# A change to a kernel

A Trainium2 kernel in Tile. Each change is traced through the code before it is run; then its result is given, and at the end why.

## The inputs

From the reference program:

~~~python
D_MODEL = 1024
BATCH = 1
SEQ = 512
DEPTH = 2
D_BRANCH = 512
M_HEADS = 4
M_HEAD_DIM = D_BRANCH // M_HEADS
M_CHUNK = 64
M_CONV = 4
R_BLOCKS = 8
R_BLOCK_DIM = D_BRANCH // R_BLOCKS
R_CONV = 4
R_C = 8.0
A_HEADS = 8
A_HEAD_DIM = D_BRANCH // A_HEADS
IDX_HEADS = 8
IDX_DIM = 64
TOPK_MAX = 256
Q_BLOCK = 128
ROPE_THETA = 10000.0
D_FF = 3 * D_MODEL
FFN_CONV = 3
EPS = 1e-6
IN_SPLITS = (
    2 * D_BRANCH,
    D_BRANCH,
    D_BRANCH,
    M_HEADS,
    M_HEADS,
    D_BRANCH,
    D_BRANCH,
    D_BRANCH,
    D_BRANCH,
    D_BRANCH,
    IDX_HEADS * IDX_DIM,
    IDX_DIM,
    IDX_HEADS,
    3 * D_MODEL,
)
N_IN = sum(IN_SPLITS)
CHUNK = 64
D_RWKV = D_MODEL // 2
HEAD_SIZE = 64
N_HEADS = D_RWKV // HEAD_SIZE
D_DECAY_LORA = max(32, int(round(1.8 * D_MODEL ** 0.5 / 32)) * 32)
D_AAA_LORA = max(32, int(round(1.8 * D_MODEL ** 0.5 / 32)) * 32)
D_MV_LORA = max(32, int(round(0.7 * D_MODEL ** 0.5 / 32)) * 32)
D_POOL = D_MODEL // 2
N_MOD = 6 * D_MODEL
def setup_inputs(seed=0):
    out = dict(first_inputs(seed))
    for name, value in second_inputs(seed + 1).items():
        if name != "x":
            out[name + "_2"] = value
    return out
def setup_inputs(seed=0):
    import zlib
    import numpy as np
    out = dict(_drawn_inputs(seed))
    spreads = {}
    factors = {'mlstm_conv_b': 5.5,
     'mlstm_i_bias': 64.0,
     'mlstm_norm': 5.305,
     'rglru_b_a': 44.713,
     'rglru_b_x': 23.775,
     'ffn_conv_b': 3.239,
     'norm_final': 2.729,
     'v_down_2': 2.987,
     'mu_v_2': 7.021,
     'w_up_2': 8.0,
     'a0_2': 8.0,
     'v0_2': 64.0,
     'v_up_2': 2.956,
     'k_k_2': 15.22,
     'k_a_2': 4.192,
     'lnx_g_2': 10.987,
     'lnx_b_2': 60.595,
     'pool_scale_2': 9.388,
     'norm_ffn': 4.118,
     'norm2_g_2': 3.491}
    for name, (base, spread) in spreads.items():
        noise = np.random.default_rng([zlib.crc32(name.encode()), seed]).standard_normal(out[name].shape)
        drawn = base * np.exp(spread * noise) if base else spread * noise
        out[name] = __import__('jax').numpy.asarray(drawn.astype(out[name].dtype))
    for name, factor in factors.items():
        out[name] = (out[name] * factor).astype(out[name].dtype)
    return out
~~~

## The kernel

This version passes the check below. Parts that the changes do not touch are left out, as marked.

~~~python
from contextlib import ExitStack, contextmanager
import ml_dtypes
import numpy as np
import concourse.bass as bass
import concourse.tile as tile
from concourse import mybir
from concourse._compat import with_exitstack
F32 = mybir.dt.float32
BF16 = mybir.dt.bfloat16
F32R = mybir.dt.float32r
I32 = mybir.dt.int32
ACTF = mybir.ActivationFunctionType
# ... lines 13 to 26 left out
RWC = 64
PW = (2, 4, 8, 16)
EXP_HALF = 0.6065306597126334
# ... lines 30 to 61 left out
UNITS = weight_units()
# ... lines 63 to 129 left out
def pack(inp):
    inp = {k: np.asarray(v) for k, v in inp.items()}
    W = {}
# ... lines 133 to 264 left out
def kernel_body(ctx: ExitStack, tc: tile.TileContext, aps: dict, out: bass.AP, taps=None, stop=None,
                           start=None):
    nc = tc.nc
    V, A, G, T = nc.vector, nc.scalar, nc.gpsimd, nc.tensor
# ... lines 269 to 287 left out
    def U(name, tag, shape=(128, 512), dt=F32):
        return cur[tag][0].tile(list(shape), dt, name=name, tag="u" + tag)
    def SM(name, n, bufs=4):
        return sp.tile([128, n], F32, name=name, tag=name, bufs=bufs)
    def MX(name, tag="lin", banks=1):
        return cur[tag][0].tile([128, banks * 512], F32, name=name, tag="p" + tag)
# ... lines 294 to 324 left out
    def C(n, lo=0, hi=None):
        k, a, b = CST[n]
        return cst[k][:, a + lo:(b if hi is None else a + hi)]
# ... lines 328 to 332 left out
    def split(src, nm, tag, scale=1.0, ltag=None):
# ... lines 334 to 343 left out
    def wunit(key, g, tag=None, sub=None):
        sub = sub or V.tensor_tensor
        i = UIDX[key, g]
        _, _, kt, n = UNITS[i]
# ... lines 348 to 368 left out
    later = []
# ... lines 370 to 385 left out
        for _ in lin_steps(*a, **k):
# ... lines 387 to 464 left out
        yield from lin_steps(key, 4, hs, ev, first=first, fine=fine)
# ... lines 466 to 471 left out
    def rsqrt(v, n, nm):
        y = SM(nm + "y", n)
        t = SM(nm + "t", n)
        V.tensor_scalar(y.bitcast(I32), v.bitcast(I32), -0.5, float(0x5F3759DF), op0=ALU.mult, op1=ALU.add)
        for _ in range(3):
            V.tensor_mul(t, y, y)
            V.scalar_tensor_tensor(t, t, -0.5, v, op0=ALU.mult, op1=ALU.mult)
            V.scalar_tensor_tensor(y, t, 1.5, y, op0=ALU.add, op1=ALU.mult)
        return y
    def square(k, sl=ALL, g=None, last=False):
        for acc, sc in ((sums[0], 1.0),) + (((sums[1], g[:, k:k + 1]),) if g is not None else ()):
# ... lines 483 to 485 left out
            sq = U("sq", "v")
            A.activation(sq[:, sl], x[k][:, sl], ACTF.Square, scale=sc)
            if not last and (k < 4 or acc is sums[0] and k < 7 and sl is HALVES[1]):
                G.tensor_tensor(acc[:, sl], acc[:, sl], sq[:, sl], op=ALU.add)
            else:
                V.tensor_add(acc[:, sl], acc[:, sl], sq[:, sl])
    def bcast(r, dst, sl):
# ... lines 493 to 495 left out
        R = MX("R", first_of("pb", "ch", "nm"))
        T.matmul(R[:, sl], C("ones"), dg, start=True, stop=True)
        A.copy(dst[:, sl], R[:, sl])
    def rms_finish(sl, twice=False):
        ms = MX("ms", first_of("pb", "ch", "nm"))
        with behind() if newest else ExitStack():
            for t in range(4 if twice else 2):
                o = sl.start + t % 2 * 128
                mm = T.matmul(ms[:, t:t + 1], sums[t // 2][:, o:o + 128], C("ones", 0, 1), start=True, stop=True)
        newest[:] = [mm.ins]
        n = 4 if twice else 2
        v = SM("rmsv", 4, 2)[:, :n]
# ... lines 508 to 511 left out
        r = rsqrt(v, n, "rms")
# ... lines 513 to 519 left out
    def normed(g, shift=None):
        hs = [(U("hH", "h", dt=F32R), U("hL", "h", dt=F32R)) for _ in range(KD)]
        def half(sl):
            for k in range(KD):
# ... lines 524 to 526 left out
                if shift is None:
                    A.copy(H, h)
                    if k in (1, 3, 5):
                        G.tensor_tensor(L, h, H.bitcast(F32), op=ALU.subtract)
                    else:
                        given[:] = [V.tensor_sub(L, h, H.bitcast(F32)).ins]
                else:
                    A.activation(H, h, ACTF.Identity, bias=shift[:, k:k + 1], scale=1.0)
                    V.scalar_tensor_tensor(L, h, shift[:, k:k + 1], H.bitcast(F32), op0=ALU.add, op1=ALU.subtract)
# ... lines 536 to 539 left out
    def norm_halves(name, l):
# ... lines 541 to 551 left out
        def one():
            later.extend([[D1, lambda: next(st[0])], [D2, spread]])
        def other():
            run_later()
            later.extend([[d3, lambda: next(st[1])], [d4, spread2]])
        return one, other
    def gain_shift(name, l):
# ... lines 559 to 566 left out
        gn = SM("gn", 8, 1)
        V.tensor_mul(gn, gains[l][:, 0:8], VC("nfin"))
        return gn, mods[l][:, 0:8]
    def taps_conv(ps, taps_w, bias, nt, tag="v"):
        y = U("cv", tag)
        A.activation(y, ps, ACTF.Identity, bias=bias, scale=taps_w[nt - 1])
# ... lines 573 to 575 left out
    def both(*gens):
        gens = [iter(g_) for g_ in gens]
        while gens:
# ... lines 579 to 582 left out
    def together(*gens):
        for _ in both(*gens):
            pass
    def lent(gen, n):
        for _ in range(n):
# ... lines 588 to 590 left out
    def merge(*a, **k):
        for _ in merge_steps(*a, **k):
            pass
    def merge_steps(key_g, key_b, l, hs, ys, merged, tag, ytag, fine=0, done=None, bank="lin"):
        yhl = [split(y, "y", ytag, sc) for y, sc in ys]
        gt = []
        def evg(m, ps):
            t = U("gt", tag)
            A.activation(t, ps, ACTF.Tanh, scale=0.5)
            gt.append(t)
        def evb(m, ps):
# ... lines 602 to 605 left out
            else:
                t = U("mt", tag)
                i = V.scalar_tensor_tensor(t, gt[m], 1.0, ps, op0=ALU.add, op1=ALU.mult)
                G.tensor_tensor(merged[m], merged[m], t, op=ALU.add)
# ... lines 610 to 613 left out
        for _ in range(8):
            for st in sg, sb:
                while not next(st):
# ... lines 617 to 620 left out
    def rope_tables():
# ... lines 622 to 627 left out
        V.tensor_scalar(ang, ang, C("inv"), None, op0=ALU.mult)
# ... lines 629 to 636 left out
        for dst, ph in ((S2, 0.0), (C2, 0.25)):
            k = U("kk", "t")
            V.tensor_scalar(k, ang, float(np.float32(1 / two_pi)), ph, op0=ALU.mult, op1=ALU.add)
            V.tensor_scalar(k, k, MAGIC, None, op0=ALU.add)
            V.tensor_scalar(k, k, MAGIC, None, op0=ALU.subtract)
# ... lines 642 to 649 left out
    def rope_sines():
        for dst, r in angles:
            A.activation(dst, r, ACTF.Sin)
        V.tensor_scalar(CS["s"], CS["s"], C("sgn"), None, op0=ALU.mult)
    def rope(q, n, o, ps=None):
# ... lines 655 to 658 left out
        G.tensor_tensor(sw[:n], sw[:n], CS["s"][:n], op=ALU.mult)
        G.tensor_tensor(o[:n], o[:n], sw[:n], op=ALU.add)
        return r
    def rope_ev(lst, nm, tag):
        def ev(m, ps):
            q = U("rq", "t")
            A.copy(q, ps)
# ... lines 666 to 669 left out
    def dsa_mask(j, qi, kid, wcol, masks):
        wd = 128 * (j + 1)
        acc = U("sc", "sc")
        for h in range(8):
            e, p = h % 2, h // 2
            ps = MX("is", "pb")
            qe = qi[p][e]
            for i, t in enumerate(kid):
                T.matmul(ps[:, :wd], qe[:, j * 128:j * 128 + 128], t[:, :wd], start=(i == 0), stop=(i == 1))
            rl = U("rl", "rl")
            A.activation(rl[:, :wd], ps[:, :wd], ACTF.Relu, scale=64 ** -0.5 * 8 ** -0.5)
# ... lines 681 to 686 left out
        V.tensor_add(acc[:, wd - 128:wd], acc[:, wd - 128:wd], C("dmask"))
        for r in range(TOPK // 8):
            m8 = SM("m8", 8)
# ... lines 690 to 694 left out
    def dsa_attend(j, q, k, v, mk, yc):
        wd = 128 * (j + 1)
        pv = MX("pv", "pv")
        lgs, pts = {}, {}
        def logits(p):
            (qh, ql), (kh, kl) = q[p], k[p]
            at = MX("at", "a2", 2)
            pss = [at[:, e * 512:e * 512 + 512] for e in range(2)]
            for i, (q_, k_) in enumerate(((qh, kh), (ql, kh), (qh, kl))):
                for e, ps in enumerate(pss):
                    r = slice(64 * e, 64 * e + 64)
                    T.matmul(ps[:, :wd], q_[r, j * 128:j * 128 + 128], k_[r, :wd], start=(i == 0), stop=(i == 2))
            return pss
        def softmax(h, ps):
            lg = lgs[h] = U("lg", "t")
            mrow = SM("mrow", 1, 8)
            V.tensor_tensor_reduce(out=lg[:, :wd], in0=ps[:, :wd], in1=mk, scale=64 ** -0.5, scalar=-3e38,
                                   op0=ALU.add, op1=ALU.max, accum_out=mrow)
            nm = SM("nmrow", 1, 8)
            V.tensor_scalar(nm, mrow, -1.0, None, op0=ALU.mult)
            sm = SM("srow", 1, 8)
            A.activation(lg[:, :wd], lg[:, :wd], ACTF.Exp, bias=nm, accum_out=sm)
            rs = SM("rrow", 1, 8)
            V.reciprocal(rs, sm)
            A.activation(lg[:, :wd], lg[:, :wd], ACTF.Copy, scale=rs)
        def transposed(h):
            tp = MX("tp", "pb")
            for i in range(j + 1):
                T.transpose(tp[:, i * 128:i * 128 + 128], lgs[h][:, i * 128:i * 128 + 128], ident)
            pts[h] = U("pt", "t")
            A.copy(pts[h][:, :wd], tp[:, :wd])
        def values(p):
            for i in range(j + 1):
                for h in (2 * p, 2 * p + 1):
                    r = slice(64 * (h % 2), 64 * (h % 2) + 64)
                    T.matmul(pv[r, p * 128:p * 128 + 128], v[i][:, h * 64:h * 64 + 64],
# ... lines 731 to 744 left out
        for p in range(4):
            A.copy(yc[p][:, j * 128:j * 128 + 128], pv[:, p * 128:p * 128 + 128])
    def dsa(q, k, v, masks, yc):
        for j in range(4):
            while j not in masks:
                yield
            yield from dsa_attend(j, q, k, v, masks[j], yc)
    def mgates(smt, l, out):
# ... lines 753 to 756 left out
        G.memset(T1, 0.0)
        V.tensor_copy(pick[r], ident[r, 64:68])
        af = U("af", "rl")
        A.activation(af[r], smt[rf], ACTF.Abs, bias=ifb[rf], scale=1.0)
        A.activation(af[r], af[r], ACTF.Exp, scale=-1.0)
        yield
        A.activation(af[r], af[r], ACTF.Ln, bias=1.0)
        ls = U("ls", "rl")
        V.tensor_scalar(ls[r], smt[rf], ifb[rf], 0.0, op0=ALU.add, op1=ALU.min)
        yield
        V.tensor_scalar(T1[r], smt[r], ifb[r], None, op0=ALU.add)
# ... lines 768 to 771 left out
        V.tensor_tensor_scan(g[r], C("ones")[r, 0:1].to_broadcast([4, S]), ls[r], 0.0, op0=ALU.mult, op1=ALU.add)
# ... lines 773 to 775 left out
        V.tensor_tensor_scan(m[r], ls[r], T1[r], 0.0, op0=ALU.add, op1=ALU.max)
# ... lines 777 to 780 left out
        A.activation(T1[rf], m[r], ACTF.Exp, scale=-1.0)
        yield
        Gt = [U("GtH", "t", dt=F32R), U("GtL", "fd", dt=F32R)]
        A.copy(Gt[0][r], ls[r])
# ... lines 785 to 788 left out
    def mlstm(T1, Gt, q, k, v, mo, ya):
        r = slice(64, 68)
        tp = MX("tc", "pb")
        for t in range(4):
            T.transpose(tp[:, t * 128:t * 128 + 128], T1[:, t * 128:t * 128 + 128], ident)
        col = SM("mcol", 4 * 36, 1).rearrange("p (t c) -> p t c", t=4)
        A.copy(col, tp.rearrange("p (t c) -> p t c", t=4)[:, :, 64:100])
        rest = iter(())
        for h in range(4):
            gb = MX("gb", "pb")
            for i, t in enumerate(Gt):
                T.matmul(gb, pick[r, h:h + 1].to_broadcast([4, 128]), t[r], start=(i == 0), stop=(i == 1))
            gs = U("gs", "t")
            A.copy(gs, gb)
            md = U("md", "t")
            V.tensor_add(md.rearrange("p (t c) -> p t c", t=4), gs.rearrange("p (t c) -> p t c", t=4),
                         C("cmask").unsqueeze(1).to_broadcast([128, 4, 128]))
            P = []
            for i in range(4):
                D = U("D", "t")
                A.activation(D[:, i * 128:i * 128 + 128], md[:, i * 128:i * 128 + 128], ACTF.Exp, bias=col[:, i, h:h + 1])
                if i < 3:
                    A.activation(D[:, i * 128 + 128:], gs[:, i * 128 + 128:], ACTF.Exp, bias=col[:, i, h:h + 1])
                sp_ = MX("sp", "pb")
                T.matmul(sp_[:, i * 128:], k[h][:, i * 128:i * 128 + 128], q[h][:, i * 128:], start=True, stop=True)
# ... lines 814 to 819 left out
            st = SM("bst", 24, 2).rearrange("p (t c) -> p t c", t=4)
            mv = SM("bmv", 8, 2).rearrange("p (t c) -> p t c", t=4)
            for j in range(4):
                o = MX("o", "pb")
                for i in range(j + 1):
                    T.matmul(o[:, :129], P[i][:, j * 128:j * 128 + 128], v[i][:, h, :], start=(i == 0), stop=(i == j))
                A.copy(num[:, j, :], o[:, :129])
# ... lines 827 to 829 left out
            dn = SM("dn", 4, 2)
            V.scalar_tensor_tensor(dn, num[:, :, 128], -1.0, num[:, :, 128], op0=ALU.mult, op1=ALU.max)
            V.tensor_tensor(dn, dn, col[:, :, 32 + h], op=ALU.max)
            rd = SM("rd", 4, 2)
            V.reciprocal(rd, dn)
            vv = SM("vv", 4, 2)
# ... lines 836 to 838 left out
            rs = rsqrt(vv, 4, "mrs")
            V.tensor_mul(rd, rd, rs)
            yield
            def give(h, num, mv, rd):
                for j in range(4):
                    V.tensor_scalar(num[:, j, :128], num[:, j, :128], mv[:, j, 0:1], rd[:, j:j + 1], op0=ALU.subtract,
                                    op1=ALU.mult)
                for _ in range(3):
                    yield
                yt = MX("yt", "pb")
                for j in range(4):
                    T.transpose(yt[:, j * 128:j * 128 + 128], num[:, j, :128], ident)
# ... lines 851 to 853 left out
        for _ in rest:
            yield
        yield
    def rglru(l, xc, gl):
# ... lines 858 to 860 left out
        spl, t0, hb = tmp[:, 0:4], tmp[:, 4:8], tmp[:, 8:16]
        lam = VC("lam", l)
        A.activation(t0, lam, ACTF.Abs)
        A.activation(t0, t0, ACTF.Exp, scale=-1.0)
        A.activation(t0, t0, ACTF.Ln, bias=1.0)
        V.tensor_scalar(spl, lam, -1.0, 0.0, op0=ALU.mult, op1=ALU.max)
        V.tensor_add(spl, spl, t0)
        V.tensor_scalar(spl, spl, 2.0, None, op0=ALU.mult)
        V.tensor_scalar(hb[:, 0:4], VC("rba", l), 0.5, None, op0=ALU.mult)
        V.tensor_scalar(hb[:, 4:8], VC("rbx", l), 0.5, None, op0=ALU.mult)
# ... lines 871 to 878 left out
        for i in range(4):
            tr.append(U("tr", "t"))
            ti = U("ti", "t")
            for nm, t, c in (("wa", tr[i], i), ("wx", ti, 4 + i)):
                ps = MX("rps", "pb")
                T.matmul(ps, wax[nm][:, i * 128:i * 128 + 128], xc[i], start=True, stop=True)
                A.activation(t, ps, ACTF.Tanh, bias=hb[:, c:c + 1], scale=0.5)
            dec.append(U("dec", "fm"))
            A.activation(dec[i], tr[i], ACTF.Exp, bias=ns[:, i:i + 1], scale=ns[:, i:i + 1])
            A.activation(tr[i], tr[i], ACTF.Tanh, bias=spl[:, i:i + 1], scale=spl[:, i:i + 1])
            V.scalar_tensor_tensor(xc[i], ti, 1.0, xc[i], op0=ALU.add, op1=ALU.mult)
            yield
        for i in range(4):
            A.activation(tr[i], tr[i], ACTF.Sqrt, scale=0.25)
# ... lines 893 to 897 left out
    def ffn(l, hs, chunks, names, glu, upd, nxt):
        gs = [{} for _ in chunks]
# ... lines 900 to 938 left out
    def mix1(l):
# ... lines 940 to 943 left out
        tap(f"h{l}", [h for h, _ in hs])
        v = []
        def ev_v(t, ps):
            vt = U("v", "fd")
            A.copy(vt, ps)
# ... lines 949 to 953 left out
        lin_fm(("sm", l), 1, hs, lambda m, ps: A.copy(smt, ps))
        wcol = SM("wcol", 48, 1).rearrange("p (t c) -> p t c", t=4)
        def columns():
            tp = MX("wt")
            for t in range(4):
                T.transpose(tp[:, t * 128:t * 128 + 128], smt[:, t * 128:t * 128 + 128], ident)
            A.copy(wcol, tp.rearrange("p (t c) -> p t c", t=4)[:, :, 64:76])
        soon.append(columns)
        kf = U("kf", "t")
        rope(smt, 64, kf)
        kid = []
        qi, q, k = [], [], []
        masks = {0: C("dmask")}
        roped = []
        def ev_qi(m, ps):
            rq = U("rq", "t")
            A.copy(rq, ps)
            roped.append(U("qo", "t"))
            i = rope(rq, 128, roped[m], ps)
            if m:
                with tc.issue_after(i.ins):
                    if m == 1:
                        A.dma_start(kf[64:128], kf[0:64])
                        kid.extend(split(kf, "k", "fd"))
                    heads(m - 1)
        def heads(m):
            o = roped[m]
            qi.append([])
            for e in range(2):
                t = U("qe", "fm", dt=F32R)
                high, low = slice(64 * e, 64 * e + 64), slice(64 - 64 * e, 128 - 64 * e)
                A.copy(t[high], o[high])
                V.tensor_sub(t[low], o[high], t[high].bitcast(F32))
                qi[m].append(t)
        def chosen(pace):
            n = 0
            for _ in range(4):
                yield
            for j in (1, 2, 3):
                for _ in dsa_mask(j, qi, kid, wcol, masks):
                    yield
                    n += 100 - pace[j - 1]
                    while n >= pace[j - 1]:
# ... lines 997 to 1006 left out
        yc = [U("yc", "fd") for _ in range(4)]
        cw, cb = VC("cw", l), VC("cb", l)
        qk, mv, mo = [], [], []
        def ev_qk(m, ps):
            y = taps_conv(ps, [cw[:, t * 8 + m:t * 8 + m + 1] for t in range(4)], cb[:, m:m + 1], 4)
            s = x[m]
            A.activation(s, y, ACTF.Tanh, scale=0.5)
            V.scalar_tensor_tensor(s, s, 1.0, y, op0=ALU.add, op1=ALU.mult)
            qk.append(s)
        def ev_mv(t, ps):
            vt = U("mv", "fm", (128, 4, 129))
            A.copy(vt[:, :, :128], ps.rearrange("p (h d) -> p h d", h=4))
            G.memset(vt[:, :, 128:129], 1.0)
            mv.append(vt)
        def ev_mo(m, ps):
            t = U("mo", "fm")
            A.activation(t, ps, ACTF.Tanh, scale=0.5)
# ... lines 1024 to 1031 left out
        def gates():
            while 3 not in masks:
# ... lines 1034 to 1036 left out
        for _ in lent(dense, 6):
# ... lines 1038 to 1045 left out
        def ev_rg(m, ps):
            gl.append(U("rg", "fd"))
            A.copy(gl[m], ps)
# ... lines 1049 to 1058 left out
        mnh = SM("mnh", 4, 1)
# ... lines 1060 to 1092 left out
    def final_norm(g):
        def half(sl):
            for k in range(KD):
                A.activation(x[k][:, sl], x[k][:, sl], ACTF.Copy, scale=g[:, k:k + 1])
                E = G if sl is HALVES[0] or k % 3 == 2 else V
# ... lines 1098 to 1105 left out
    def ada_begin():
        csilu[:] = [U("csilu", "cs") for _ in range(2)]
        for i, t in enumerate(csilu):
            nc.sync.dma_start(t, bass.AP(tensor=aps["c"].tensor, offset=aps["c"].offset + i * 512, ap=[[0, 128], [1, 512]]))
            ct = U("ctanh", "ada")
            A.activation(ct, t, ACTF.Tanh, scale=0.5)
            V.scalar_tensor_tensor(t, ct, 1.0, t, op0=ALU.add, op1=ALU.mult)
            G.tensor_scalar(t, t, 0.5, None, op0=ALU.mult)
    def ada_part(after):
# ... lines 1115 to 1117 left out
        sm = SM("adah", 2)
        with tc.issue_after(after):
            for i, t in enumerate(csilu):
                w = U("adaw", "ada")
                nc.sync.dma_start(w, aps["ada"][l, g, :, i * 512:i * 512 + 512])
                V.tensor_tensor_reduce(out=w, in0=w, in1=t, scale=1.0, scalar=0.0, op0=ALU.mult, op1=ALU.add,
# ... lines 1124 to 1126 left out
            if g == 47:
                for i, n in enumerate(("n1", "n2")):
# ... lines 1129 to 1141 left out
    def mix2(l):
# ... lines 1143 to 1147 left out
        om = SM("om", 15, 1)
        hb = SM("h2b", 12, 1)
        with tc.issue_after(settled[0]):
            V.tensor_scalar(om, mu, -1.0, 1.0, op0=ALU.mult, op1=ALU.add)
            for i, n in enumerate(("w0", "a0", "v0")):
                V.tensor_scalar(hb[:, 4 * i:4 * i + 4], VC(n, l), 0.5, None, op0=ALU.mult)
        def shift(y_, ps, c):
            A.activation(y_, ps, ACTF.Identity, bias=0.0, scale=om[:, c:c + 1])
# ... lines 1156 to 1161 left out
        ss, rr, kf = [], [], []
# ... lines 1163 to 1167 left out
        A.activation(ss[0][0:64], ss[0][0:64], ACTF.Tanh)
        for i in (1, 2):
            n = 128 if i == 1 else 96
            A.activation(ss[i][:n], ss[i][:n], ACTF.Tanh, scale=0.5)
            V.tensor_scalar(ss[i][:n], ss[i][:n], 0.5, 0.5, op0=ALU.mult, op1=ALU.add)
        rows = {"wup": ("wa2", 0, 64), "aup": ("wa2", 64, 128), "vup": ("gv", 96, 128)}
        def lora(nm, src, i, tag="T2"):
            ps = MX("lo", tag)
            n, lo, hi = rows[nm]
            T.matmul(ps, wsm[n][lo:hi, i * 128:i * 128 + 128], src[lo:hi], start=True, stop=True)
# ... lines 1178 to 1181 left out
            nc.sync.dma_start(xd[k], x[k])
        rw = Rwkv(l, ss, rr, kf, vf, y, lora, hb)
        def preps(p):
            while len(kf) <= p:
                yield
            yield from rw.prep(p)
            while len(rr) <= p:
                yield
            rw.prep_r(p)
        def kr():
            banks = ("lin", "lin", "T2")
            yield from lin_steps(("2k", l), 4, hs, shift_ev(kf, 4, "kf", "f"), tag=banks, fine=2)
            yield from lin_steps(("2r", l), 4, hs, shift_ev(rr, 0, "rr", "f"), tag=banks, fine=2)
        together(kr(), *[preps(p) for p in range(4)])
        def ev_vf(m, ps):
            t = U("vs", "v")
            A.activation(vf[m], ps, ACTF.Identity, bias=0.0, scale=om[:, 8 + m:9 + m])
# ... lines 1199 to 1205 stand in the diff
            z = U("yb2", "f")
            A.copy(z, ps)
            yb.append(z)
            later.append([20, lambda: pool(g)])
        def pool(g):
            win, z = PW[g], yb[g]
            cs = U("cs", "v")
            V.tensor_tensor_scan(cs, C("ones")[:, 0:1].to_broadcast([128, S]), z, 0.0, op0=ALU.mult, op1=ALU.add)
            d = U("d", "v")
            V.tensor_mul(d[:, :win], cs[:, :win], C("invc", g * 16, g * 16 + win))
            V.tensor_sub(d[:, win:], cs[:, win:], cs[:, :S - win])
            V.tensor_sub(d[:, :win], d[:, :win], z[:, :win])
            V.scalar_tensor_tensor(d[:, win:], d[:, win:], 1.0 / win, z[:, win:], op0=ALU.mult, op1=ALU.subtract)
            def project():
                p2 = MX("p2")
                T.matmul(p2, pwt[:, g * 128:g * 128 + 128], d, start=True, stop=True)
                A.copy(z, p2)
                pooled.append(z)
            later.insert(0, [14, project])
# ... lines 1225 to 1227 left out
        def ev_g1(m, ps):
            gt1.append(U("gt1", "bk%d" % (m // 4)))
            A.activation(gt1[m], ps, ACTF.Tanh, scale=0.5)
        def ev_b1(m, ps):
            merged[m] = U("mg", "f")
            V.scalar_tensor_tensor(merged[m], gt1[m], 1.0, ps, op0=ALU.add, op1=ALU.mult)
        def beside():
            yield from lin_steps(("2v", l), 4, hs, ev_vf, tag=("lin", "T2"), fine=2)
            yield from lin_steps(("2p", l), 4, hs, ev_p, fine=2)
            for n, st in enumerate(lin_steps(("2g1", l), 8, hs, ev_g1, fine=2)):
                yield
                if n % 2 and len(yhl1) < len(pooled) and n >= 22:
                    i = len(yhl1)
                    yhl1.append(split(pooled[i], "y", "f", psc[:, i:i + 1]))
        def tails():
            for _ in range(4):
                yield
            rw.tail()
        yhl1 = []
        fill = beside()
# ... lines 1248 to 1253 stand in the diff
        for Q in range(NQ - 1):
            together(tails(), rw.chain(Q), rw.ready(Q + 1), lent(fill, 9))
        for _ in fill:
            pass
        run_later()
        while len(yhl1) < 4:
            i = len(yhl1)
            yhl1.append(split(pooled[i], "y", "f", psc[:, i:i + 1]))
        wg, sg = split(small("g0", l, "f"), "g", "f"), split(ss[1], "s", "f")
        wt, st = U("wt", "f", dt=F32R), U("st", "f", dt=F32R)
        for t, src, lo in ((wt, wsm["gv"], slice(32, 64)), (st, ss[2], slice(64, 96))):
            A.copy(t[0:96], src[0:96])
            V.tensor_sub(t[lo], src[lo], t[lo].bitcast(F32))
        together(tails(), rw.chain(NQ - 1), lin_steps(("2pr1", l), 8, yhl1, ev_b1, fine=2))
        gt0 = []
        def ev_g0(m, ps):
            gt0.append(U("gt0", "f"))
            A.activation(gt0[m], ps, ACTF.Tanh, scale=0.5)
        def gate():
            for p in range(4):
                yield
                gp = MX("gp", "ch")
                o = slice(p * 128, p * 128 + 128)
                for i, (w_, s_) in enumerate(((wg[0], sg[0]), (wg[0], sg[1]), (wg[1], sg[0]), (wt[0:96], st[0:96]))):
                    T.matmul(gp, w_[:, o], s_, start=(i == 0), stop=(i == 3))
# ... lines 1279 to 1286 left out
        def ev_b0(m, ps):
            t = U("mt", "f")
            i = V.scalar_tensor_tensor(t, gt0[m], 1.0, ps, op0=ALU.add, op1=ALU.mult)
            G.tensor_tensor(merged[m], merged[m], t, op=ALU.add)
# ... lines 1291 to 1294 left out
        def halve(m):
            mhl.append(split(merged[m], "m", "bk%d" % (m // 4), 0.5, "ar"))
        lin_fm(("2pr0", l), 8, yhl, ev_b0, tag="T2")
# ... lines 1298 to 1301 left out
    def ffn2(l):
        md = mods[l]
        hs = ready.pop()
        def glu(c, m, ps):
            y = U("sg", "y")
            A.activation(y, ps, ACTF.Silu)
            def fin(ps_u):
                V.tensor_mul(y, y, ps_u)
                return y, 1.0
            return fin
        ffn(l, hs, [4] * 5 + [2], ("2fg%d", "2fu%d", "2fd%d"), glu, upd(md, 40), ("mix2", l + 1) if l < DEPTH - 1 else ("final", 0))
        tap(f"2xf{l}", x)
    def c4(t):
        return t.rearrange("p (c t) -> p c t", c=4)
    def msk(n, hi=128):
        return C(n)[:hi].unsqueeze(1).to_broadcast([hi, 4, CST[n][2] - CST[n][1]])
    class Rwkv:
# ... lines 1319 to 1356 stand in the diff
                A.copy(rb, rn.unsqueeze(2).to_broadcast([128, 8, 64]))
            yield
            yield
            Rn = MX("Rn", "ch")
            for t in range(4):
                T.transpose(Rn[:, t * 128:t * 128 + 128], rb[:, 2 * t:2 * t + 2].rearrange("p h d -> p (h d)"), ident)
            kk = U("kkn", "f")
# ... lines 1364 to 1379 stand in the diff
                bk = U("bk", "bk%d" % q, (128, 4, 2, 64))
# ... lines 1381 to 1393 stand in the diff
                hs_ = slice(q * 256, q * 256 + 256)
                V.tensor_mul(self.AR[2 * p + q][:, :, 1], c4(self.W[p][:, hs_]), c4(rr[:, hs_]))
            V.scalar_tensor_tensor(rr, rr, VC("rk", self.l)[:, p:p + 1], self.k2[p], op0=ALU.mult, op1=ALU.mult)
        def values(self, p):
            vf, y = self.vf, self.y
            if self.l:
                nc.sync.dma_start(y[p], vfd[p])
                ps = self.lora("vup", self.ss[2], p, tag="ch")
                sv = U("sv", "f")
                A.activation(sv, ps, ACTF.Tanh, bias=self.hb[:, 8 + p:9 + p], scale=0.5)
                G.tensor_tensor(y[p], y[p], vf[p], op=ALU.subtract)
                V.scalar_tensor_tensor(sv, sv, 1.0, y[p], op0=ALU.add, op1=ALU.mult)
                V.scalar_tensor_tensor(vf[p], sv, 0.5, vf[p], op0=ALU.mult, op1=ALU.add)
            else:
                nc.sync.dma_start(vfd[p], vf[p])
        def bonus(self, p):
            bp = MX("bp")
            T.matmul(bp, C("bones"), self.rr[p], start=True, stop=True)
            V.tensor_mul(self.y[p], self.vf[p], bp)
        def begin(self):
            self.states = [t.rearrange("p (i q v) -> p i q v", i=2, q=4)[:, i] for t in sums for i in range(2)]
        def invert(self):
            AR, BK, NC = self.AR, self.BK, self.NC
# ... lines 1417 to 1423 stand in the diff
                        T.matmul(ams[h][:, p], BK[2 * p + c // 4][r, c % 4].rearrange("p s t -> p (s t)"),
                                 AR[2 * p + c // 4][r, c % 4].rearrange("p s t -> p (s t)"), start=True, stop=True)
                for h in range(2):
                    ah = self.AH[c, h] = U("ah", "f", (128, 4, 128))
                    V.tensor_mul(ah, ams[h], msk("mA"))
                    for e in range(2):
                        r = slice(64 * h + 32 * e, 64 * h + 32 * e + 32)
                        A.activation(src[r, :, 4 * c:4 * c + 4],
                                     ah[r, :, 32 * e:32 * e + 32].rearrange("s p t -> s t p"), ACTF.Copy, scale=-1.0)
                if c % 2:
                    yield
            V.transpose(sums2, room)
            Tn = sums2.rearrange("q (t s) -> q t s", t=32)
            V.memset(sums2[:, ::33], 1.0)
            for j in range(1, 31):
                mid = 32 - (31 - j) // 2
                cut = [(lo, hi, U("tm", "f")[:, :(hi - lo) * j].rearrange("q (t s) -> q t s", t=hi - lo))
# ... lines 1441 to 1449 left out
        def ready(self, Q):
            BK = self.BK
            tn = U("tn", "f", (128, 16, 32))
            X = U("X", "f", (128, 16, 32))
            px = MX("px", "T2").rearrange("p (q c) -> p q c", q=16)
            four = [(e, slice(64 * h, 64 * h + 32), slice(64 * h + 32, 64 * h + 64), self.AH[2 * Q + e, h])
                    for e in range(2) for h in range(2)]
            for n, (i, up, lo, ah) in enumerate(four):
                c = 2 * Q + i
                for e, r in enumerate((up, lo)):
                    cp_ = (A.copy, V.tensor_copy, G.tensor_copy)[(2 * n + e) % 3] if Q else V.tensor_copy
# ... lines 1461 to 1465 left out
            for p in range(4):
                for i, up, lo, ah in four:
                    T.matmul(px[lo, 4 * i + p], ah[up, p, 32:64], tn[up, 4 * i + p], start=True, stop=True)
            A.copy(X[32:64, 0:8], px[32:64, 0:8])
            A.copy(X[96:128, 0:8], px[96:128, 0:8])
            yield
            for e in range(2):
                c = 2 * Q + e
                bt = c4(MX("bt", "T2"))
                for p in range(4):
                    T.transpose(bt[:, p], BK[2 * p + c // 4][:, c % 4].rearrange("p s t -> p (s t)"), ident)
                bkt = U("bkt", "f", (128, 4, 128))
                A.copy(bkt, bt)
                for p in range(4):
                    self.BKT[p, c] = bkt[:, p]
                yield
            p2 = MX("p2", "T2").rearrange("p (q c) -> p q c", q=16)
            for p in range(4):
                for i, up, lo, ah in four:
                    T.matmul(p2[up, 4 * i + p], X[lo, 4 * i + p], ah[lo, p, 32:64], start=True, stop=True)
            for i, up, lo, ah in four:
                A.activation(ah[up, :, 32:64], p2[up, 4 * i:4 * i + 4], ACTF.Copy, scale=-1.0)
            yield
        def chain(self, Q):
            AR, AH, BKT, wc, vf, y, NC = self.AR, self.AH, self.BKT, self.wc, self.vf, self.y, self.NC
# ... lines 1491 to 1493 left out
            vt = MX("vt", "ch")
            for p in range(4):
                T.transpose(vt[:, p * 128:p * 128 + 128], vf[p][:, Q * 128:Q * 128 + 128], ident)
            vts = U("vts", "f")
            A.copy(vts, vt)
            yield
            uvs, olds = [], []
            for e in range(2):
                uv = U("uv", "f", (128, 4, 2, 64))
                for h in range(2):
                    A.copy(uv[half[1 - h], :, h],
# ... lines 1505 to 1507 left out
            R = MX("R1", "ch").rearrange("p (e q v) -> p e q v", e=2, q=4)
            for e in range(2):
                for p in range(4):
                    for h in range(2):
                        T.matmul(R[half[h], e, p], AH[2 * Q + e, h][half[1 - h], p, 0:64], uvs[e][half[1 - h], p, h],
                                 start=True, stop=True)
            Rv = U("Rv", "f", (128, 2, 4, 64))
            A.activation(Rv, R, ACTF.Copy, scale=-1.0)
            yield
            for e in range(2):
# ... lines 1518 to 1521 left out
                if st is not None:
                    R = pv4(MX("R", "ch"))
                    for p in range(4):
                        for h in range(2):
                            T.matmul(R[half[h], p], AR[2 * p + q][half[h], cc, 0], st[half[h], p], start=True, stop=True)
                    V.scalar_tensor_tensor(Rs, R, -1.0, Rs, op0=ALU.mult, op1=ALU.add)
                    yield
                up_ = pv4(MX("up", "ch"))
                for p in range(4):
                    for h in range(2):
                        T.matmul(up_[half[h], p], AH[c, h][half[h], p, 0:64], Rs[half[h], p], start=True, stop=True)
                A.copy(uv[half[0], :, 0], up_[half[0]])
                V.tensor_copy(uv[half[1], :, 1], up_[half[1]])
                yield
                if c < NC - 1:
                    sn = pv4(MX("sn", "ch"))
                    for p in range(4):
                        for h in range(2):
                            T.matmul(sn[half[h], p], BKT[p, c][:, half[h]], uv[:, p, h], start=True, stop=True)
                    new = self.states[c % 4]
                    w_ = wc[:, c].unsqueeze(2).to_broadcast([128, 4, 64])
# ... lines 1543 to 1549 left out
            yps = [MX("yp", "ch").rearrange("p (i q v) -> p i q v", i=2, q=4) for _ in range(2)]
            for p in range(4):
                for h, e in ((0, 0), (1, 1), (0, 1), (1, 0)):
                    c = 2 * Q + e
                    if olds[e] is not None:
                        T.matmul(yps[h][half[e], 0, p], AR[2 * p + c // 4][half[h], c % 4, 1], olds[e][half[h], p],
                                 start=True, stop=True)
            for p in range(4):
                for h in range(2):
                    for e in range(2):
                        T.matmul(yps[h][half[e], 1, p], AH[2 * Q + e, h][:, p, 64:128], uvs[e][:, p, h], start=True,
                                 stop=True)
            yn = U("yn", "f", (128, 4, 2, 64))
            for h in range(2):
                r = slice(0, 128)
                if olds[0] is None:
                    A.copy(yn[half[0], :, h], yps[h][half[0], 1])
                    r = half[1]
                A.copy(yn[r, :, h], yps[h][r, 1])
                V.tensor_add(yn[r, :, h], yn[r, :, h], yps[h][r, 0])
            yield
            bs = SM("gst", 48, 2).rearrange("p (q h c) -> p q h c", q=4, h=2)
            mv = SM("gmv", 16, 2).rearrange("p (q h c) -> p q h c", q=4, h=2)
# ... lines 1573 to 1576 left out
            vv = SM("gvv", 8, 2)
            V.tensor_scalar(vv.rearrange("p (q h) -> p q h", q=4), mv[:, :, :, 1], EPS_GN, None, op0=ALU.add)
            rs = rsqrt(vv, 8, "gn")
# ... lines 1580 to 1583 left out
            def tail():
                yt = MX("ytt", "ch")
                for p in range(4):
                    T.transpose(yt[:, p * 128:p * 128 + 128], yn[:, 2 * p:2 * p + 2].rearrange("p h v -> p (h v)"), ident)
# ... lines 1588 to 1591 left out
            if Q < NC // 2 - 1:
                self.tails.append(tail)
            else:
                for _ in range(5):
                    yield
                tail()
        def tail(self):
            while self.tails:
                self.tails.pop(0)()
    try:
        ps_f = dict(lin=4, nm=1, x=3)
        with phase(dict(rope=2), {}):
            for l in range(DEPTH):
                with phase(dict(fd=20, sc=3, rl=2, t=8, fm=16), dict(lin=2, pv=1, pb=3, a2=1)):
                    if l == 0:
                        one, other = norm_halves("mix1", 0)
                        def sumsq(sl):
                            acc = None
                            for t in x2:
                                sq = U("sq", "v")
                                A.activation(sq.rearrange("p (k s) -> p k s", k=2), t[:, :, sl], ACTF.Square)
                                if acc is None:
                                    acc = sq
                                else:
                                    V.tensor_add(acc, acc, sq)
# ... lines 1617 to 1620 left out
                        def second():
# ... lines 1622 to 1626 left out
                            later.append([1, tables])
# ... lines 1628 to 1637 left out
        for l in range(DEPTH):
            with phase(dict(bk0=4, bk1=4, ar=8, room=1, f=33), dict(lin=2, ch=3, T2=3)):
# ... lines 1640 to 1646 left out
def kernel(**inputs):
# ... lines 1648 to 1659 left out
    return np.ascontiguousarray(r.results[0]["out_0_dram"].T)[None]
~~~

## The check

Each version is built for the chip and then run in the instruction-level simulator with its race detector on. The run must end, and the outputs must be finite and agree with the reference within bounds. A version can fail by a data race, a semaphore race, a deadlock, NaN or inf, wrong values, a read of memory that it has not written, or a refusal by the build. The simulator fills memory that was never written with NaN and refuses most reads of bytes that still belong to an earlier tile. Tile gives a tile its slot at its first write; tiles of one tag take their slots in the order in which the code first writes them, while other ready work may be reordered; a deadlock over slots is found when the kernel is built.

## Change 1, to the kernel above

~~~diff
--- before.py
+++ after.py
@@ -1199,7 +1199,6 @@
             A.activation(t, ps, ACTF.Identity, bias=0.0, scale=mu[:, 8 + m:9 + m])
             G.tensor_tensor(vf[m][:, 1:], vf[m][:, 1:], t[:, :S - 1], op=ALU.add)
             rw.values(m)
-            later.append([14, lambda: rw.bonus(m)])
         pwt = small("pw", l, "f")
         yb, pooled = [], []
         def ev_p(g, ps):
@@ -1248,6 +1247,8 @@
         for _ in lent(fill, 4):
             pass
         together(rw.invert(), lent(fill, 27))
+        for m in range(4):
+            later.insert(m, [8, lambda m=m: rw.bonus(m)])
         rw.begin()
         NQ = S // (2 * RWC)
         together(rw.ready(0), lent(fill, 5))
@@ -1319,38 +1320,45 @@
         NC = S // RWC
         def __init__(self, l, ss, rr, kf, vf, y, lora, hb):
             self.l, self.ss, self.rr, self.kf, self.vf, self.y, self.lora, self.hb = l, ss, rr, kf, vf, y, lora, hb
-            self.AR, self.BK, self.W, self.k2 = [], [], [], []
+            self.AR, self.BK, self.W, self.k2 = {}, {}, {}, {}
             self.ka = SM("ka", 8, 2)
             with tc.issue_after(settled[0]):
                 V.tensor_scalar(self.ka[:, 0:4], VC("ka", l), 0.5, None, op0=ALU.mult)
                 V.tensor_scalar(self.ka[:, 4:8], VC("ka", l), -0.5, 1.0, op0=ALU.mult, op1=ALU.add)
+            self.eb = SM("eb", 1, 2)
+            G.memset(self.eb, -0.5 * EXP_HALF)
             self.wc = SM("wc", self.NC * 4, 2).rearrange("p (c q) -> p c q", c=self.NC)
-            self.AH, self.BKT, self.tails, self.sq = {}, {}, [], []
+            self.AH, self.BKT, self.tails, self.sq, self.rn = {}, {}, [], [], []
             self.st = None
         def prep(self, p):
             l, ss, kf, lora, hb, NC = self.l, self.ss, self.kf, self.lora, self.hb, self.NC
             ps, ps2 = lora("wup", ss[0], p), lora("aup", ss[0], p)
             lw = U("lw", "f")
             A.activation(lw, ps, ACTF.Tanh, bias=hb[:, p:p + 1], scale=0.5)
-            G.tensor_scalar(lw, lw, -0.5 * EXP_HALF, -0.5 * EXP_HALF, op0=ALU.mult, op1=ALU.add)
+            a = U("a", "f")
+            A.activation(a, ps2, ACTF.Tanh, bias=hb[:, 4 + p:5 + p], scale=0.5)
+            A.activation(lw, lw, ACTF.Identity, bias=self.eb, scale=-0.5 * EXP_HALF)
             Lc = U("Lc", "f")
             V.tensor_tensor_scan(Lc, C("cs"), lw, 0.0, op0=ALU.mult, op1=ALU.add)
-            a = U("a", "f")
-            A.activation(a, ps2, ACTF.Tanh, bias=hb[:, 4 + p:5 + p], scale=0.5)
             yield
             kcol = VC("kk", l)[:, p:p + 1]
             sq = U("ksq", "f")
             self.sq.append(A.activation(sq, kf[p], ACTF.Square, scale=kcol).ins)
             yield
-            n2 = MX("n2", "ch")
+            if p % 2 == 0:
+                self.n2 = MX("n2", "ch")
+            n2 = self.n2
             for t in range(4):
-                T.matmul(n2[:, 2 * t:2 * t + 2], sq[:, t * 128:t * 128 + 128], C("hsel"), start=True, stop=True)
-            nv = SM("knv", 8)
-            V.tensor_scalar(nv, n2[:, 0:8], 1e-24, None, op0=ALU.max)
-            rn = rsqrt(nv, 8, "kn")
+                T.matmul(n2[:, 8 * (p % 2) + 2 * t:8 * (p % 2) + 2 * t + 2], sq[:, t * 128:t * 128 + 128], C("hsel"),
+                         start=True, stop=True)
+            if p % 2:
+                nv = SM("knv", 16)
+                V.tensor_scalar(nv, n2[:, 0:16], 1e-24, None, op0=ALU.max)
+                self.rn.append(rsqrt(nv, 16, "kn"))
+            while len(self.rn) <= p // 2:
+                yield
+            rn = self.rn[p // 2][:, 8 * (p % 2):8 * (p % 2) + 8]
             for _ in range(3):
-                yield
-            while len(self.sq) < min(p + 2, 4):
                 yield
             rb = U("rnb", "f", (128, 8, 64))
             with tc.issue_after(self.sq[-1]):
@@ -1364,16 +1372,13 @@
             V.scalar_tensor_tensor(kk, kf[p], kcol, Rn, op0=ALU.mult, op1=ALU.mult)
             k2 = U("k2", "f")
             A.activation(k2, a, ACTF.Identity, bias=self.ka[:, 4 + p:5 + p], scale=self.ka[:, p:p + 1])
-            G.tensor_tensor(k2, k2, kf[p], op=ALU.mult)
-            yield
+            V.tensor_mul(k2, k2, kf[p])
             W = U("W", "f")
             A.activation(W, Lc, ACTF.Exp)
-            Wi = U("Wi", "f")
-            A.activation(Wi, Lc, ACTF.Exp, scale=-1.0)
-            G.tensor_tensor(Lc, Lc, lw, op=ALU.subtract)
-            A.activation(Lc, Lc, ACTF.Exp)
+            A.activation(Lc, Lc, ACTF.Exp, scale=-1.0)
+            Wi = Lc
             V.scalar_tensor_tensor(a, a, 1.0, kk, op0=ALU.add, op1=ALU.mult)
-            G.tensor_copy(self.wc[:, :, p], W.rearrange("p (c t) -> p c t", c=NC)[:, :, RWC - 1])
+            A.copy(self.wc[:, :, p], W.rearrange("p (c t) -> p c t", c=NC)[:, :, RWC - 1])
             yield
             for q in range(2):
                 hs_ = slice(q * 256, q * 256 + 256)
@@ -1381,13 +1386,14 @@
                 for h in range(2):
                     r = slice(64 * h, 64 * h + 64)
                     V.scalar_tensor_tensor(bk[r, :, h], c4(a[r, hs_]), 0.5, c4(Wi[r, hs_]), op0=ALU.mult, op1=ALU.mult)
-                    G.tensor_tensor(bk[r, :, 1 - h], c4(k2[r, hs_]), c4(Wi[r, hs_]), op=ALU.mult)
+                    V.tensor_mul(bk[r, :, 1 - h], c4(k2[r, hs_]), c4(Wi[r, hs_]))
                 ar = U("ar", "ar", (128, 4, 2, 64))
-                V.tensor_mul(ar[:, :, 0], c4(Lc[:, hs_]), c4(kk[:, hs_]))
-                self.BK.append(bk)
-                self.AR.append(ar)
-            self.W.append(W)
-            self.k2.append(k2)
+                V.tensor_mul(ar[:, :, 0, 1:], c4(W[:, hs_])[:, :, :RWC - 1], c4(kk[:, hs_])[:, :, 1:])
+                A.copy(ar[:, :, 0, 0], c4(kk[:, hs_])[:, :, 0])
+                self.BK[2 * p + q] = bk
+                self.AR[2 * p + q] = ar
+            self.W[p] = W
+            self.k2[p] = k2
         def prep_r(self, p):
             rr = self.rr[p]
             for q in range(2):
@@ -1417,7 +1423,7 @@
             room = U("room", "room", (128, 2 * S))
             src = self.inv = room.rearrange("q (t x) -> q t x", t=32)
             for c in range(NC):
-                ams = [c4(MX("am", "T2")) for _ in range(2)]
+                ams = [c4(MX("am", ("T2", "ch")[c % 2])) for _ in range(2)]
                 for p in range(4):
                     for h in range(2):
                         r = slice(64 * h, 64 * h + 64)
~~~

### Trace

**1. Hunks in order.**
- `ev_vf`: the deferred `rw.bonus(m)` with count 14 is removed.
- After `together(rw.invert(), lent(fill, 27))`: four entries `[8, lambda m=m: rw.bonus(m)]` are inserted at positions 0..3 of `later`. This touches bank tag "lin", `rr`, `vf` and `y`.
- `__init__`: `AR, BK, W, k2` become dicts; a new `eb` [128,1] tile and a list `rn` appear.
- `prep`, first part: `lw`'s affine moves from G to A, and `a` is written before `Lc`.
- `prep`, norm: one `n2` bank (tag "ch") serves two values of p, and `knv` goes from 8 to 16 columns.
- `prep`, decay: `Wi` becomes `Lc` in place, `exp(Lc-lw)` goes, and G operations move to V and A.
- `prep`, `ar`: built from a shifted `W` plus a copy of column 0.
- `invert`: `am` alternates tags "T2" and "ch".

**2. `eb`.** Is it written before its first read? `G.memset(self.eb, -0.5 * EXP_HALF)` is in `__init__`, and `prep` runs after construction. The new line gives `-0.5*EXP_HALF*tanh + eb`, which is the old `mult, add` with both constants `-0.5 * EXP_HALF`. A [128,1] SBUF bias is a legal ACTIVATE operand. Cross-engine order from G to A is a tracked tile dependency. Clean.

**3. Shared `n2`.** Can p=2 replace `self.n2` before p=1 picks it up? `preps(p)` starts when `len(kf) > p`, and each `prep` has two yields before the `n2` block. p=1 starts no later than p=2 and stands earlier in `together`'s argument list, so it reaches `n2 = self.n2` first. Likewise p=0 creates the tile before p=1 needs it, and p=2 before p=3.

Columns: p=0 writes 0..7 (t=3 gives 6:8), p=1 writes 8..15 (t=3 gives 14:16). `nv` reads 0:16, all written by those eight matmuls. Every matmul has `start=True`, which clears bits over the whole bank. The Trainium skill's PSUM page says that only bits are cleared, not data, and nothing here accumulates, so p=0's eight columns survive. The read follows all writes by tile dependencies.

**4. Generator wait.** `while len(self.rn) <= p // 2: yield`: p=0 waits for p=1's append, and p=2 for p=3's. p=1 needs `kf[1]` and p=3 needs `kf[3]`, both delivered by `kr()`, which does not wait on the preps in the printed lines. For p=3, `rn[1]` exists at once. No endless loop. The slice for p=1 is columns 8:16, shape [128,8], which broadcasts to [128,8,64] as before.

Slots: "ch" has 3 banks. Each pair's order is `n2`, then an `Rn` per p. `n2` is held until the odd p's `tensor_scalar`, which depends on no `Rn` of that pair. Two `n2` and one `Rn` fit. `kny`, `knt` and `knv` have four slots, and only two calls occur per layer. Their growth is tens of bytes per slot.

**5. `issue_after(self.sq[-1])`.** The removed wait let `sq[-1]` be a later p's Square. Now it is whichever was traced last. Any such Square is already traced before the `rb` copy, so the edge points backward. That closes the cycle question.

**6. `Wi = Lc`.** `W` = exp(Lc) reads `Lc`, then `A.activation(Lc, Lc, ACTF.Exp, scale=-1.0)` overwrites it with the same index in and out. Both are on ACT, with tile tracking of the write after read. No later line in the printed `prep` wants the raw `Lc`: `Lc - lw` is removed together with its consumer. `lw` ends at the scan.

**7. Shifted decay.** Formerly `ar[:, :, 0]` = exp(Lc−lw)·kk. The scan multiplies the previous state by `C("cs")`; if that constant resets at each 64-step chunk, Lc[t]−lw[t] = Lc[t−1] inside a chunk and 0 at t=0. The constant's definition is left out. The use `wc = W[..., RWC-1]`, one decay per chunk of 64, agrees with a reset.

With q=0, `c4(W[:, 0:256])` is [128,4,64]. The slice `:63` pairs with `kk[1:]` and `ar[..., 1:]`, all [128,4,63]. Column 0 is exp(0)·kk = kk, written by `A.copy(ar[:, :, 0, 0], ...)`, [128,4] on both sides. Row 1 is still written by `prep_r`. All of `ar` is covered.

**8. Dicts.** Keys 2p+q run 0..7, `W` and `k2` 0..3. Readers use `self.AR[2 * p + q]`, `BK[2 * p + c // 4]` and `self.W[p]`; `prep_r(p)` runs after `prep(p)`. Independent of finish order.

**9. G to V and A moves.** `V.tensor_mul(bk[r, :, 1 - h], c4(k2[r..]), c4(Wi[r..]))`: both SBUF inputs start at partition 64h, the same quadrant, so the VectorE two-quadrant hazard that the Trainium skill describes does not arise. The `wc` copy on A is a strided SBUF read. Legal.

**10. `am`.** Per c, two tiles from one tag of three banks: c=0 "T2", c=1 "ch". Each is read by `V.tensor_mul(ah, ams[h], ...)` before the next use of its slot. Other "ch" tiles in that window, such as `lora("vup", ..., tag="ch")`, are evicted by A with no data dependence on `am`. No ring appears.

**11. The moved bonus.** Does `y[p]` get its bonus before a tail consumes it? `chain(0)` appends its tail, which a following trip's `tails()` runs after four yields. Between the insertion and that moment lie `lent(fill, 5)`, `lent(fill, 9)` and about four more steps, near 18. If every entry counts down per step, count 8 expires inside trip Q=0. If only the head counted, m=3 would come last, after 32 counts.

The countdown body is left out. That the countdown is joint is a guess. `lambda m=m` binds each m. `bonus` reads `rr[m]` after `prep_r`, and `vf[m]` after `rw.values(m)` in 2v. For l=1 the `y[p]` temporary is consumed in `values` first.

**12. Longer life of `rr`.** `rr` (tag "f", 33 slots) now survives `invert`, beside 16 `ah`, the `tm` tiles and up to four `yb`. 16+4+4 = 24, plus `ss`, small weights and `ready(0)`'s `tn`, `X` and two `bkt`, comes to about 32. Whether `vf` and `y` share the tag is not printed, so the total cannot be formed. `Wi` is gone and `lw` ends earlier, but that helps in `prep`, not here. It stays a risk.

**13. Weighing.** The algebra, operands, PSUM sharing and generator order all close. What remains is the countdown for `bonus` and "f" pressure during `invert`, both resting on unseen lines. The riskiest new access is `nv`'s read of `n2[:, 0:16]`, closed by the column offset `8 * (p % 2) + 2 * t`. The forecast is a pass; a slot deadlock would be the likeliest failure, then wrong values.

Verdict before the run: it passes the check (chance of passing: 77 in 100).

### Result

The version passed the check. It also gave the right result on a Trainium2 chip.

## Why change 1 passed

A near version produced NaN or inf:

~~~text
NonfiniteError: gst_20482 has 82 nonfinite elements, 10.677083333333332%
~~~

From that version to this one:

~~~diff
--- before.py
+++ after.py
@@ -1321,5 +1321,5 @@
         def __init__(self, l, ss, rr, kf, vf, y, lora, hb):
             self.l, self.ss, self.rr, self.kf, self.vf, self.y, self.lora, self.hb = l, ss, rr, kf, vf, y, lora, hb
-            self.AR, self.BK, self.W, self.k2 = [], [], [], []
+            self.AR, self.BK, self.W, self.k2 = {}, {}, {}, {}
             self.ka = SM("ka", 8, 2)
             with tc.issue_after(settled[0]):
@@ -1391,8 +1391,8 @@
                 V.tensor_mul(ar[:, :, 0, 1:], c4(W[:, hs_])[:, :, :RWC - 1], c4(kk[:, hs_])[:, :, 1:])
                 A.copy(ar[:, :, 0, 0], c4(kk[:, hs_])[:, :, 0])
-                self.BK.append(bk)
-                self.AR.append(ar)
-            self.W.append(W)
-            self.k2.append(k2)
+                self.BK[2 * p + q] = bk
+                self.AR[2 * p + q] = ar
+            self.W[p] = W
+            self.k2[p] = k2
         def prep_r(self, p):
             rr = self.rr[p]
~~~

The easiest place to break is the order in which the four `prep` generators finish. An even p now stops at `while len(self.rn) <= p // 2:` until the odd p appends `rsqrt(nv, 16, "kn")`. If `both` steps its generators in argument order once per round (its body is left out), p=0 has already yielded in the round in which p=1 appends. p=1 passes its own loop at once, so from there it runs one round ahead and stores its tiles first. The same holds for 3 over 2.

The passing version stores under `self.BK[2 * p + q] = bk`, `self.AR[2 * p + q] = ar`, `self.W[p] = W` and `self.k2[p] = k2`, so finish order cannot alter what an index means. That rule comes from the code.

The near version differs only by `append` to lists. With that stepping the order there becomes 1, 0, 3, 2, while `prep_r`, `invert`, `ready` and `chain` still index by p and `self.wc[:, :, p]` stays keyed by p. `AR`, `BK` and `W` of one pair of heads then meet another's `rr`, `vf` and decay. Likely the recurrence then grows until `gst`, the statistics in `chain`, holds the 82 nonfinite elements; the message names only that tile.

The trace in hindsight. The forecast was right, and step 8 holds the deciding line: "Independent of finish order". It did not derive that the new wait makes p=1 finish before p=0, so it treated the dicts as a brief check. Step 13 is false in ranking: "The riskiest new access is `nv`'s read" — the near version keeps that read and still fails; the keyed stores are what differ. Step 7's chunk reset, step 11's joint countdown and step 12's total for tag "f" rested on left-out lines or a guess. The pass settles that the values agree, that each bonus is early enough and that the slots suffice for this program. It does not show how the countdown works.

To carry over. When a change makes one generator wait for a later sibling's result, step the rounds to see which finishes first, and check that every list that these generators fill by `append` after that wait and that is read by index is keyed by that index instead.
